# A change to a kernel

A Trainium2 kernel in Tile. Each change is traced through the code before it is run; then its result is given, and at the end why.

## The inputs

From the reference program:

~~~python
D_MODEL = 1024
BATCH = 1
SEQ = 512
DEPTH = 2
GRID_W = 64
CTX_LEN = 256
CHUNK = 128
A_GROUPS = 4
A_W = D_MODEL // 2
A_GROUP_DIM = A_W // A_GROUPS
B_HEAD_DIM = 64
B_W = D_MODEL // 2
B_HEADS = B_W // B_HEAD_DIM
WIN_H = 8
WIN_W = 16
MIX_IN = 2 * A_W + 3 * B_W
MIX_OUT = A_W + B_W
CONV_K = 31
CONV_W = D_MODEL
FFN = 4 * D_MODEL
N_EVEN = (DEPTH + 1) // 2
N_ODD = DEPTH // 2
EPS = 1e-6
NEG = -1e30
kernel_name = "hybrid_gmlp_natten_conformer_dit"
_drawn_inputs = setup_inputs
def setup_inputs(seed: int = 0) -> dict:
    key = jax.random.key(seed)
    ks = jax.random.split(key, 24)
    f32 = jnp.float32
    nrm = lambda k, shape, s: jax.random.normal(k, shape, f32) * s
    D = D_MODEL
    return {
        "x": nrm(ks[0], (BATCH, SEQ, D), 1.0),
        "c": nrm(ks[1], (BATCH, D), 1.0),
        "ctx": nrm(ks[2], (BATCH, CTX_LEN, D), 1.0),
        "c_ctx": nrm(ks[3], (D,), 1.0),
        "w_mod": nrm(ks[4], (DEPTH, D, 6 * D), 0.5 * D ** -0.5),
        "b_mod": nrm(ks[5], (DEPTH, 6 * D), 0.02),
        "norm_g": 1.0 + nrm(ks[6], (DEPTH, 2, D), 0.05),
        "w_in": nrm(ks[7], (N_EVEN, D, MIX_IN), D ** -0.5),
        "w_out": nrm(ks[8], (N_EVEN, MIX_OUT, D), MIX_OUT ** -0.5),
        "ln_v_g": 1.0 + nrm(ks[9], (N_EVEN, A_W), 0.05),
        "w_sp": nrm(ks[10], (N_EVEN, A_GROUPS, CHUNK, CHUNK), CHUNK ** -0.5),
        "b_sp": 1.0 + nrm(ks[11], (N_EVEN, A_GROUPS, CHUNK), 0.1),
        "rpb": nrm(ks[12], (N_EVEN, B_HEADS, 2 * WIN_H - 1, 2 * WIN_W - 1), 0.1),
        "w_pw1": nrm(ks[13], (N_ODD, D, 2 * CONV_W), D ** -0.5),
        "b_pw1": nrm(ks[14], (N_ODD, 2 * CONV_W), 0.02),
        "w_dw": nrm(ks[15], (N_ODD, CONV_K, CONV_W), CONV_K ** -0.5),
        "b_dw": nrm(ks[16], (N_ODD, CONV_W), 0.02),
        "ln_c_g": 1.0 + nrm(ks[17], (N_ODD, CONV_W), 0.05),
        "ln_c_b": nrm(ks[18], (N_ODD, CONV_W), 0.02),
        "w_pw2": nrm(ks[19], (N_ODD, CONV_W, D), CONV_W ** -0.5),
        "b_pw2": nrm(ks[20], (N_ODD, D), 0.02),
        "w_ff1": nrm(ks[21], (DEPTH, D, FFN), D ** -0.5),
        "w_ff2": nrm(ks[22], (DEPTH, FFN, D), FFN ** -0.5),
        "final_g": 1.0 + nrm(ks[23], (D,), 0.05),
    }
def setup_inputs(seed=0):
    import zlib
    import numpy as np
    out = dict(_drawn_inputs(seed))
    spreads = {}
    factors = {'ctx': 129.424,
     'ln_v_g': 7.194,
     'b_sp': 3.472,
     'rpb': 52.464,
     'b_pw1': 8.0,
     'b_dw': 8.0,
     'ln_c_g': 6.062,
     'ln_c_b': 28.23,
     'b_pw2': 8.0,
     'c_ctx': 8.0}
    for name, (base, spread) in spreads.items():
        noise = np.random.default_rng([zlib.crc32(name.encode()), seed]).standard_normal(out[name].shape)
        drawn = base * np.exp(spread * noise) if base else spread * noise
        out[name] = __import__('jax').numpy.asarray(drawn.astype(out[name].dtype))
    for name, factor in factors.items():
        out[name] = (out[name] * factor).astype(out[name].dtype)
    return out
~~~

## The kernel

This version passes the check below. Parts that the changes do not touch are left out, as marked.

~~~python
import math
from collections import deque
from contextlib import ExitStack
import numpy as np
import concourse.bass as bass
import concourse.tile as tile
from concourse import mybir
from concourse._compat import with_exitstack
F32 = mybir.dt.float32
F32R = mybir.dt.float32r
AF = mybir.ActivationFunctionType
ALU = mybir.AluOpType
AX = mybir.AxisListType
P = 128
D = 1024
KC = D // P
T = 512
TC = 256
H = T // 2
EPS = 1e-6
NEG = -1e30
CONV_K = 31
PAD = CONV_K // 2
VECTOR_CONV = (1, 2)
V_BMOD = 0
V_NG = V_BMOD + 96
V_FG = V_NG + 32
V_LNV = V_FG + 8
V_BPW1 = V_LNV + 4
V_WDW = V_BPW1 + 16
V_BDW = V_WDW + 8 * CONV_K
V_LCG = V_BDW + 8
V_LCB = V_LCG + 8
V_BPW2 = V_LCB + 8
NV = V_BPW2 + 8
C_ID = 0
C_HEAD = C_ID + P
C_TAP = C_HEAD + 2
C_MASK = C_TAP + 32
NC_ = C_MASK + 3 * 256
KSTART = [0, 8, 24, 32]
KKIND = [0, 1, 1, 2]
@with_exitstack
def body(ctx: ExitStack, tc: tile.TileContext, I: dict, out: bass.AP):
# ... lines 45 to 47 left out
    cp = ctx.enter_context(tc.tile_pool(name="consts", bufs=1))
    wp = ctx.enter_context(tc.tile_pool(name="weights", bufs=1))
    bp = ctx.enter_context(tc.tile_pool(name="blocks", bufs=1))
    pp = ctx.enter_context(tc.tile_pool(name="psum", bufs=8, space=bass.MemoryType.PSUM))
    uid = [0]
    def nm(s):
        uid[0] += 1
        return f"{s}_{uid[0]}"
    def bank():
        return pp.tile([P, 512], F32, tag="ps", name=nm("ps"))
    def blk(dt=F32, s="b"):
        return bp.tile([P, 512], dt, tag="blk", name=nm(s), bufs=18)
    def slot(dt=F32, cols=512, s="t"):
        return bp.tile([P, cols], dt, tag="tmp", name=nm(s), bufs=6)
    def small(cols=8, s="sm"):
        return bp.tile([P, cols], F32, tag="small", name=nm(s), bufs=24)
    HALVES = [(0, H), (H, T)]
    def mm3(ps, w, a, first, last):
        pe.matmul(ps, w[0], a[0], start=first, stop=False)
        pe.matmul(ps, w[1], a[0], start=False, stop=False)
        pe.matmul(ps, w[0], a[1], start=False, stop=last)
    def split(hi, lo, src, e=None, el=None):
        (e or act.copy)(hi, src)
        (el or dve).tensor_tensor(lo, src, hi.bitcast(F32), op=ALU.subtract)
    class Pieces:
        def __init__(self, parts):
            self.parts = parts
        def __getitem__(self, at):
            _, k, c = at
            return self.parts[k // 2][:, k % 2, c]
    class Weights:
        def __init__(self, srcs):
            self.srcs = srcs
            self.raws, self.his, self.extra = {}, {}, {}
            self.loaded = self.cut = self.used = self.freed = 0
        def load(self):
            n = self.loaded
            if n >= len(self.srcs):
                return
            self.loaded += 1
            t = wp.tile([P, KC, 256], F32, tag="raw", name=nm("raw"), bufs=2)
            sync.dma_start(t, self.srcs[n].rearrange("p (k c) -> p k c", c=256))
            self.raws[n] = t
        def piece(self, i, q, el=None):
            if q == 0:
                if i in self.extra:
                    parts = self.extra[i]()
                else:
                    hl = [wp.tile([P, KC, 256], F32R, tag=t, name=nm(t), bufs=2) for t in ("whi", "wlo")]
# ... lines 97 to 105 left out
        def pieces(self, n=1, el=None):
            for _ in range(n):
                i, q = divmod(self.cut, 4)
                held = sum(t not in self.extra for t in range(self.freed, i))
                if i >= self.loaded or (held > 1 and i not in self.extra):
                    return
                self.piece(i, q, el)
        def use(self):
            i = self.used
            self.used += 1
            while self.cut < 4 * (i + 1):
                before = self.cut
                self.pieces()
                assert self.cut > before
            return self.his.pop(i)
        def free(self):
            self.freed += 1
# ... lines 123 to 131 left out
    W = Weights([w_in[i] for i in (4, 5, 8, 9, 6, 7, 2, 3, 0, 1)] + [I["w_out"][i] for i in range(4)]
                + ff_srcs[0] + [I["w_pw1"][i] for i in range(8)] + [I["w_pw2"][i] for i in range(4)]
                + ff_srcs[1])
    aux = deque()
    def work(us):
        while aux and us > 0:
            queue = aux[0]
            cost, go = queue.popleft()
            go()
            us -= cost
            if not queue:
                aux.popleft()
            elif len(aux) > 1:
                aux[0], aux[1] = aux[1], aux[0]
    def steps(m, w, c, acts, evac, t0=0, t1=T, ks=range(KC), every=2):
        ks = list(ks)
        ps = bank()[:, : t1 - t0]
        for n, k in enumerate(ks):
            mm3(ps, (w[0][:, k, c : c + P], w[1][:, k, c : c + P]),
                (acts[k][0][:, t0:t1], acts[k][1][:, t0:t1]), n == 0, n == len(ks) - 1)
            if n % every == every - 1 and n < len(ks) - 1:
                yield
        run(evac(m, ps, t0, t1))
        yield
    def run(gen):
        for _ in gen or ():
            pass
    def together(ms, acts, evac, t0=0, t1=T, ks=range(KC), hook=None):
        ks = list(ks)
        pss = [bank()[:, : t1 - t0] for _ in ms]
        for n, k in enumerate(ks):
            a = acts[k][0][:, t0:t1], acts[k][1][:, t0:t1]
            for (m, w, c), ps in zip(ms, pss):
                pe.matmul(ps, w[0][:, k, c : c + P], a[0], start=n == 0, stop=False)
                pe.matmul(ps, w[1][:, k, c : c + P], a[0], start=False, stop=False)
            for (m, w, c), ps in zip(ms, pss):
                pe.matmul(ps, w[0][:, k, c : c + P], a[1], start=False, stop=n == len(ks) - 1)
            if hook:
                hook(n)
        return [lambda m=m, ps=ps: evac(m, ps, t0, t1) for (m, w, c), ps in zip(ms, pss)]
    def chunk(m, w, c, acts, evac, us, ks=range(KC), t0=0, t1=T, np_=2, el=None):
        ks = list(ks)
        ps = bank()[:, : t1 - t0]
        for n, k in enumerate(ks):
            mm3(ps, (w[0][:, k, c : c + P], w[1][:, k, c : c + P]),
                (acts[k][0][:, t0:t1], acts[k][1][:, t0:t1]), n == 0, n == len(ks) - 1)
        W.pieces(np_, el)
        work(us)
        run(evac(m, ps, t0, t1))
    ma = ExitStack()
    mpa = ma.enter_context(tc.tile_pool(name="mixer_a", bufs=1))
    def aslot(dt=F32, s="a"):
        return mpa.tile([P, 512], dt, tag="ablk", name=nm(s), bufs=12)
# ... lines 185 to 192 left out
    sp = st.enter_context(tc.tile_pool(name="start", bufs=1))
    wmA = []
    def graw():
        return wp.tile([P, 2048], F32, tag="graw", name=nm("graw"), bufs=1)
    def load_wmA(i):
        w = graw() if i == 0 else sp.tile([P, 2048], F32, name=f"wmA{i}")
        sync.dma_start(w, I["wmA"][i])
        wmA.append(w.rearrange("p (k n) -> p k n", k=4))
    vec = cp.tile([P, NV], F32, name="vec")
    sync.dma_start(vec, I["vec"])
    kon = cp.tile([P, NC_], F32, name="kon")
# ... lines 204 to 213 left out
    ones = cp.tile([P, P], F32, name="ones")
    pool.memset(ones, 1.0)
    epsc = cp.tile([P, 1], F32, name="epsc")
    pool.memset(epsc, EPS)
    expo = cp.tile([P, 16], F32, name="expo")
    pool.memset(expo, -0.5)
    def vcol(base, i, n=1):
        return vec[:, base + i : base + i + n]
    def preload(func):
        act.activation(small(1, "pre"), epsc, func)
    mods = {}
    class SumSq:
        def __init__(self, e=None):
            self.acc = self.late = None
            self.e = e or dve
        def add(self, src, t0, t1):
            if self.acc is None:
                self.acc = blk(s="acc")
                self.done = 0
            if self.done < t1:
# ... lines 234 to 241 left out
        def flush(self):
            if self.late:
                sq, t0, t1 = self.late
                self.e.tensor_tensor(self.acc[:, t0:t1], self.acc[:, t0:t1], sq, op=ALU.add)
                self.late = None
        def total(self, t0, t1):
            self.flush()
            self.ps = bank()[:, : t1 - t0]
            pe.matmul(self.ps, ones, self.acc[:, t0:t1], start=True, stop=True)
        def rstd(self, t0, t1):
            r = slot(cols=t1 - t0, s="rstd")
            act.activation(r, self.ps, AF.Sqrt, bias=epsc, scale=1.0 / D)
            dve.reciprocal(r, r)
            return r
    def gain(norm, s):
        t = small(8, "gs")
        dve.scalar_tensor_tensor(t, s, 1.0, vcol(V_NG, norm * 8, 8), op0=ALU.add, op1=ALU.mult)
        return t
# ... lines 260 to 271 left out
            def low(t=t, sh=sh, hi=hi, lo=lo, k=k):
                if alt(k):
                    pool.tensor_tensor(lo, t, hi.bitcast(F32), op=ALU.subtract)
                else:
                    dve.scalar_tensor_tensor(lo, t, sh, hi.bitcast(F32), op0=ALU.add, op1=ALU.subtract)
# ... lines 277 to 279 left out
    def pair(s="h"):
        return blk(F32R, s + "hi"), blk(F32R, s + "lo")
    sc = blk(s="sc")[:, : KC * 32].rearrange("p (k m) -> p k m", m=32)
    act.activation(sc, cc, AF.Silu)
    ss = SumSq()
# ... lines 285 to 291 left out
        before = sq
    preload(AF.Sqrt)
    cB = cp.tile([P, D], F32, name="cB")
# ... lines 295 to 298 left out
    def silu_rows(i):
        ps = bank()
        pe.matmul(ps, ones, dgs[i], start=True, stop=True)
        return ps
    modA, gsA = [], []
    def mod_products(f):
# ... lines 305 to 318 left out
        m = cp.tile([P, 2, 2, 2], F32, name=f"modA{f}")
        gs = cp.tile([P, 2, 2], F32, name=f"gsA{f}")
# ... lines 321 to 328 left out
    def colA(v, k):
        f, j = divmod(k, 2)
        return gsA[f][:, v, j : j + 1], modA[f][:, v, 0, j : j + 1]
    h = [pair() for _ in range(KC)]
    q0 = [bank() for _ in range(4)]
    def first_products(ks, ns=range(4)):
        for k in ks:
            for n in ns:
                w, c = wqk[n // 2], (n % 2) * P
                mm3(q0[n], (w[0][:, k, c : c + P], w[1][:, k, c : c + P]), h[k], k == 0, k == KC - 1)
    def first_operand(f):
        run(modulate([(x0[k], *colA(0, k), h[k][0], h[k][1]) for k in (2 * f, 2 * f + 1)], r0, lambda k: False))
    pbs = {}
    pm = mod_products(0)
# ... lines 343 to 393 left out
    for l, q in gemv_srcs:
        mods[(l, q)] = cp.tile([P, 8], F32, name=f"mod{l}{q}")
# ... lines 396 to 398 left out
    def gemv_load(i):
        if i < 40:
            if gpool[0] and i % 2:
                t = gpool[0].tile([P, 2048], F32, tag="graw2", name=nm("graw2"), bufs=1)
            else:
                t = graw()
            sync.dma_start(t, I["wmB"][i])
            gemv_tile[i] = t
    def gemv(j):
        i, e = divmod(j, 2)
        l, q = gemv_srcs[j // 8]
        wv = gemv_tile[i][:, e * D : (e + 1) * D]
        dve.tensor_tensor_reduce(
            out=wv, in0=wv, in1=cB, scale=1.0, scalar=vcol(V_BMOD, l * 48 + q * 8 + j % 8),
            op0=ALU.mult, op1=ALU.add, accum_out=mods[(l, q)][:, j % 8 : j % 8 + 1])
        if e:
            del gemv_tile[i]
            while gpool[1] < (i + 3 if gpool[0] else i + 2):
                gemv_load(gpool[1])
                gpool[1] += 1
    def queue_gemv(j0, j1):
        jobs = [(1.2, lambda j=j: gemv(j)) for j in range(j0, j1)]
        if aux:
            aux[0].extend(jobs)
        else:
            aux.append(deque(jobs))
    mix = ExitStack()
    mp = mix.enter_context(tc.tile_pool(name="mixer", bufs=1))
    def mslot(dt=F32, s="m"):
        return mp.tile([P, 512], dt, tag="mblk", name=nm(s), bufs=8)
    def perm(t):
        return t.rearrange("p (b r c) -> p r b c", b=8, r=8)
    def tok(t):
        return t.rearrange("p (r b c) -> p r b c", b=8, r=8)
    q_s, k_s, v_s = {}, {}, {}
    def evac_qk(m, ps, t0, t1):
        kind, p_ = m
        if kind == "q":
            t = slot(s="qt")
            act.activation(perm(t), tok(ps), AF.Copy, scale=0.125)
            pr = (aslot(F32R, "qh"), aslot(F32R, "ql"))
            split(pr[0], pr[1], t, dve.tensor_copy)
            q_s[p_] = pr
        else:
            t = slot(s="kt")
            act.copy(perm(t), tok(ps))
            pr = tuple(mp.tile([P, T + TC], F32R, tag="keys", name=nm(n), bufs=4) for n in ("kh", "kl"))
            split(pr[0][:, :T], pr[1][:, :T], t, dve.tensor_copy)
            k_s[p_] = pr
    def first_v():
        ts = [mp.tile([P, 512], F32R, tag="s", name=nm("w3"), bufs=4) for _ in range(4)]
        lo = wp.tile([P, 2048], F32R, tag="graw", name=nm("w3"), bufs=1)
        return [[t.rearrange("p (k c) -> p k c", c=256) for t in
                 (ts if e == 0 else [lo[:, 512 * q : 512 * q + 512] for q in range(4)])] for e in range(2)]
    W.extra[2] = first_v
    W.pieces(4, pool)
    first_products((6, 7))
    cs = SumSq()
    for k in range(KC):
        cs.add(ctile[k], 0, TC)
    cs.total(0, TC)
    rc = cs.rstd(0, TC)
    hc = []
    for k in range(KC):
        t = mslot(F32R, "hc")
        hc.append((t[:, :TC], t[:, TC:]))
    run(modulate([(ctile[k], *colA(1, k), hc[k][0], hc[k][1]) for k in range(KC)], rc, lambda k: k % 2 == 1))
    preload(AF.Exp)
    for n in range(4):
        evac_qk(("qk"[n % 2], n // 2), q0[n], 0, T)
    def ctx_k(p_, w, c):
        ps = bank()[:, :TC]
        for k in range(KC):
            mm3(ps, (w[0][:, k, c : c + P], w[1][:, k, c : c + P]), hc[k], k == 0, k == KC - 1)
            if k == 3:
                yield
        hi, lo = (t[:, T:] for t in k_s[p_])
        act.copy(hi, ps)
        dve.tensor_tensor(lo, ps, hi.bitcast(F32), op=ALU.subtract)
        yield
    def turn_v(m, t):
        v = mp.tile([P, 7, P], F32, tag="vtok", name=nm("vtok"), bufs=2)
        pa, pb = bank(), bank()
        for i in range(4):
            pe.transpose(pa[:, i * P : (i + 1) * P], t[:, i * P : (i + 1) * P], ident)
        for i in range(3):
            pe.transpose(pb[:, i * P : (i + 1) * P], t[:, i * P + 64 : (i + 1) * P + 64], ident)
        act.copy(v[:, 0:4, :].rearrange("p a b -> p (a b)"), pa)
        act.copy(v[:, 4:7, :].rearrange("p a b -> p (a b)"), pb[:, : 3 * P])
        v_s[m] = v
    later = deque()
    def evac_v(m, ps, t0, t1):
        t = aslot(s="vt")
        act.copy(perm(t), tok(ps))
        later.append(lambda: turn_v(m, t))
    def do_later():
        while later:
            later.popleft()()
    vc = [mp.tile([P, 512], F32, tag="vc", name=f"vc{i}", bufs=2) for i in range(2)]
    def ctx_v(i, w, n):
        ps = bank()[:, :256]
        for k in range(KC):
            hh, hl = hc[k][0][:, n * P : (n + 1) * P], hc[k][1][:, n * P : (n + 1) * P]
            pe.matmul(ps, hh, w[0][:, k, :], start=k == 0, stop=False)
            pe.matmul(ps, hl, w[0][:, k, :], start=False, stop=False)
            pe.matmul(ps, hh, w[1][:, k, :], start=False, stop=k == KC - 1)
            if k == 3:
                yield
        act.copy(vc[n][:, i * 256 : (i + 1) * 256], ps)
        yield
    def ctx_first():
        for i in range(2):
            yield from ctx_k(i, wqk[i], P)
            W.free()
    def values(i, between=tuple):
        w = W.use()
        for e in range(2):
            yield from steps(2 * i + e, w, e * P, h, evac_v)
        yield from between()
        yield from ctx_v(i, w, 0)
        yield from ctx_v(i, w, 1)
        W.free()
        if i == 0:
            do_later()
    def project(p_):
        w = W.use()
        yield from steps(("q", p_), w, 0, h, evac_qk)
        yield from steps(("k", p_), w, P, h, evac_qk)
        yield from ctx_k(p_, w, P)
        W.free()
    biases = mp.tile([P, 13, 256], F32, name="biases")
    pool.memset(biases[:, 12, :], 0.0)
    def load_bias(hd):
        rows = mp.tile([P, 280], F32, tag="rows", name=nm("rows"), bufs=2)
        src = I["rpb"]
        for b in range(2):
            sync.dma_start(
                rows[64 * b : 64 * b + 64, :265],
                bass.AP(src.tensor, src.offset + (7 - hd) * 465 + 8 * b, [[31, 8], [1, 8], [1, 265]]))
        return rows
    def head_bias(hd, rows):
        bt = biases[:, 3 * (hd % 4) : 3 * (hd % 4) + 3, :]
        for kind, sh in enumerate((0, -8, -16)):
            for b in range(2):
                o = 264 - 16 - sh - 16 * b
                back = bass.AP(rows.tensor, rows.offset + o, [rows.ap[0], [-8, 2], [-31, 8], [-1, 8]])
                dve.tensor_tensor(
                    bt[:, kind, 128 * b : 128 * b + 128].rearrange("p (b r c) -> p b r c", r=8, c=8),
                    back,
                    kon[:, C_MASK + kind * 256 + 128 * b : C_MASK + kind * 256 + 128 * b + 128].rearrange(
                        "p (b r c) -> p b r c", r=8, c=8),
                    op=ALU.add)
    gmv = mp.tile([P, 4, 4, 2], F32, name="gmv")
    gn, sg = {}, {}
    def gelu2(dst, ps, n):
        t = slot(cols=n, s="gelu")
        act.activation(t, ps, AF.Square, scale=math.sqrt(0.044715))
        dve.scalar_tensor_tensor(t, t, 1.0, ps, op0=ALU.add, op1=ALU.mult)
        act.activation(t, t, AF.Tanh, scale=math.sqrt(2.0 / math.pi))
        dve.scalar_tensor_tensor(dst, t, 1.0, ps, op0=ALU.add, op1=ALU.mult)
    def gate(i):
        w = W.use()
        for n in range(4):
            ps = bank()[:, :256]
            for k in range(KC):
                hh, hl = h[k][0][:, n * P : (n + 1) * P], h[k][1][:, n * P : (n + 1) * P]
                pe.matmul(ps, hh, w[0][:, k, :], start=k == 0, stop=False)
                pe.matmul(ps, hl, w[0][:, k, :], start=False, stop=False)
                pe.matmul(ps, hh, w[1][:, k, :], start=False, stop=k == KC - 1)
                if k == 3:
                    yield
            if i == 0:
                gn[n] = mslot(s="gn")
            gt = gn[n][:, i * 256 : (i + 1) * 256]
            gelu2(gt, ps, 256)
            for e in range(2):
                bs = small(6, "bs")
                dve.bn_stats(bs, gt[:, e * P : (e + 1) * P])
                dve.bn_aggr(gmv[:, n, 2 * i + e, :], bs)
            yield
        W.free()
    def gate_norm(i):
        sd = small(8, "gsd")
        dve.tensor_scalar(sd.rearrange("p (n e) -> p n e", e=2), gmv[:, :, 2 * i : 2 * i + 2, 1], 4 * EPS, None, op0=ALU.add)
        pool.tensor_tensor(sd, sd, expo[:, :8], op=ALU.pow)
        for n in range(4):
            for e in range(2):
                g = 2 * i + e
                (dve if i else pool).tensor_scalar(gn[n][:, g * P : (g + 1) * P], gn[n][:, g * P : (g + 1) * P],
                                  gmv[:, n, g, 0:1], sd[:, 2 * n + e : 2 * n + e + 1],
                                  op0=ALU.subtract, op1=ALU.mult)
    def spatial(gs):
        for g in gs:
            ps = bank()
            for n in range(4):
                pe.matmul(ps[:, n * P : (n + 1) * P], gn[n][:, g * P : (g + 1) * P], gate_in["wsp"][:, g, :],
                          start=True, stop=True)
            sg[g] = aslot(s="sg")
            dve.scalar_tensor_tensor(
                sg[g].rearrange("p (n q) -> p n q", q=P), ps.rearrange("p (n q) -> p n q", q=P),
                vcol(V_LNV, g), gate_in["bsp"][:, g : g + 1, :].to_broadcast([P, 4, P]), op0=ALU.mult, op1=ALU.add)
            yield
    def evac_u(m, ps, t0, t1):
        u = slot(s="u")
        gelu2(u, ps, T)
        dve.scalar_tensor_tensor(sg[m], sg[m], 0.5, u, op0=ALU.mult, op1=ALU.mult)
    def content():
        w = W.use()
        yield from steps(0, w, 0, h, evac_u)
        yield from spatial((2, 3))
        yield from steps(1, w, P, h, evac_u)
        W.free()
    units = [(p_, j) for p_ in range(4) for j in range(4)]
    sm, pts, po, yb, tot = {}, {}, {}, {}, {}
    def scores(u):
        p_, j = units[u]
        b0 = KSTART[j] // 8
        if j == 0:
            tot[p_] = mp.tile([P, 8], F32, tag="tot", name=nm("tot"), bufs=2)
        def keys(i, e):
            t = k_s[p_][i][64 * e : 64 * e + 64, :]
            return bass.AP(t.tensor, t.offset + b0 * 64, [t.ap[0], [T - b0 * 64, 2], [1, 256]])
        pss = [bank() for e in range(2)]
        for n, (a, b) in enumerate(((0, 0), (0, 1), (1, 0))):
            for e in range(2):
                pe.matmul(pss[e].rearrange("p (a b) -> p a b", b=256),
                          q_s[p_][a][64 * e : 64 * e + 64, j * P : (j + 1) * P], keys(b, e),
                          start=n == 0, stop=n == 2)
        res = []
        for e in range(2):
            hd = 2 * p_ + e
            s = mp.tile([P, 512], F32, tag="s", name=nm("s"), bufs=4)
            t = small(4, "st")
            kind = 3 * (hd % 4) + KKIND[j]
            dve.tensor_tensor_reduce(
                out=s.rearrange("p (a b) -> p a b", b=256), in0=pss[e].rearrange("p (a b) -> p a b", b=256),
                in1=biases[:, kind : 13 : 12 - kind, :], scale=-1.0, scalar=3e38,
                op0=ALU.add, op1=ALU.min, accum_out=t[:, 0:1])
            act.activation(s, s, AF.Exp, bias=t[:, 0:1], scale=-1.0, accum_out=tot[p_][:, 4 * e + j : 4 * e + j + 1])
            res.append(s)
        sm[u] = res
    def turn(u):
        pts[u] = []
        p_, j = units[u]
        if j == 3:
            dve.reciprocal(tot[p_], tot[p_])
        for e in range(2):
            s = sm[u][e]
            pt = bank()
            for i in range(4):
                pe.transpose(pt[:, i * P : (i + 1) * P], s[:, i * P : (i + 1) * P], ident)
            t = mp.tile([P, 512], F32, tag="pt", name=nm("pt"), bufs=2)
            act.copy(t, pt)
            pts[u].append(t)
        del sm[u]
    def weigh(u):
        p_, j = units[u]
        if j == 0:
            po[p_] = bank()
        b0 = KSTART[j] // 8
        i0 = b0 // 2 if b0 % 2 == 0 else 4 + b0 // 2
        for i in range(4):
            for e in range(2):
                hd = 2 * p_ + e
                lv = v_s[p_][:, i0 + i, e * 64 : e * 64 + 64] if i < 2 else vc[i - 2][:, hd * 64 : hd * 64 + 64]
                pe.matmul(po[p_][e * 64 : e * 64 + 64, j * P : (j + 1) * P], lv,
                          pts[u][e][:, i * P : (i + 1) * P], start=i == 0, stop=i == 3)
        del pts[u]
        if j == 3:
            pr = bank()
            for i in range(4):
                for e in range(2):
                    pe.matmul(pr[64 * e : 64 * e + 64, i * P : (i + 1) * P],
                              tot[p_][:, 4 * e + i : 4 * e + i + 1].to_broadcast([P, 64]), ident,
                              start=True, stop=True)
            rs = slot(s="rs")
            act.copy(rs, pr)
            b = aslot(s="yb")
            dve.tensor_tensor(tok(b), perm(po[p_]), perm(rs), op=ALU.mult)
            yb[p_] = b
    rows = {hd: load_bias(hd) for hd in range(2)}
    for n, _ in enumerate(values(0, ctx_first)):
        if n in (6, 8):
            head_bias(n // 2 - 3, rows.pop(n // 2 - 3))
        if n > 7:
            W.pieces(1, pool)
    gemv_load(0)
    queue_gemv(0, 24)
    gate_in = {}
    def filling():
        yield from values(1)
        yield from project(2)
        yield from project(3)
        for name, s in (("bsp", I["b_sp"].partition_broadcast(P)), ("wsp", I["w_spT"])):
            gate_in[name] = mslot(s=name).rearrange("p (g q) -> p g q", q=P)
            sync.dma_start(gate_in[name], s)
        yield from gate(0)
        gate_norm(0)
        yield from gate(1)
        gate_norm(1)
        yield from spatial((0, 1))
        yield from content()
    fill = filling()
    nfill = [0]
    def more(n):
        for _ in range(n):
            if next(fill, 1) is None:
                nfill[0] += 1
            W.pieces(1, pool)
    NU = len(units)
    for u in range(NU):
        p_, j = units[u]
        if p_ < 3 and j in (0, 1):
            rows[2 * p_ + 2 + j] = load_bias(2 * p_ + 2 + j)
        scores(u)
        more(1)
        if u >= 2:
            weigh(u - 2)
        more(1)
        p_, j = units[u]
        if u >= 1:
            turn(u - 1)
        if p_ < 3 and j in (2, 3):
            head_bias(2 * p_ + j, rows.pop(2 * p_ + j))
        more(1)
        work(1 if u in (10, 11) else 2 if u < 13 else 0)
        if u in (7, 11):
            later.popleft()()
        if u >= 8:
            more(1)
    weigh(NU - 2)
    turn(NU - 1)
    more(2)
    weigh(NU - 1)
    more(100)
    y = {}
    def operand(k):
        y[k] = pair(s="y")
        split(y[k][0], y[k][1], yb[k - 4] if k > 3 else sg[k], el=pool if k % 2 else dve)
    w = W.use()
    evs = together([(2, w, 0), (3, w, P)], h, evac_u, hook=lambda n: operand((4, 5, 6, 7, 0, 1)[n - 1]) if 0 < n < 7 else None)
    W.free()
    ev = iter(evs)
    next(ev)()
    W.pieces(1, pool)
    operand(2)
    W.pieces(1, pool)
    next(ev)()
    W.pieces(1, pool)
    operand(3)
    mix.close()
    ma.close()
    xp = ctx.enter_context(tc.tile_pool(name="stream", bufs=1))
    x = xp.tile([P, KC, T], F32, name="x")
    for i in range(2):
        sync.dma_start(x[:, 4 * i : 4 * i + 4, :], I["xT"][:, 4 * i : 4 * i + 4, :])
    def residual(gate, ss):
        def evac(m, ps, t0, t1):
            dve.scalar_tensor_tensor(x[:, m, t0:t1], ps, gate[:, m : m + 1], x[:, m, t0:t1],
                                     op0=ALU.mult, op1=ALU.add)
            if ss is not None:
                ss.add(x[:, m, t0:t1], t0, t1)
        return evac
    def norm_between(acts, evac, ss, norm, l, qs, qc, evac_next, ids, third, ks=range(KC),
                     between=lambda: None, staged=True):
        (a0, a1), (b0, b1) = HALVES
        hs = [pair() for _ in range(KC)]
        W.extra[W.used + 2] = third
        w = W.use()
        for i in range(2):
            chunk(4 + i, w, i * P, acts, evac, 0, ks, np_=4, el="both")
        W.free()
        gs = gain(norm, mods[(l, qc)])
        sh = mods[(l, qs)]
        w = W.use()
        def halves(t0, t1, r):
            return modulate([(x[:, k, t0:t1], gs[:, k : k + 1], sh[:, k : k + 1],
                              hs[k][0][:, t0:t1], hs[k][1][:, t0:t1]) for k in range(KC)], r,
                            lambda k: k % 2 == 1)
        def go(gen, n=1):
            for _ in range(n):
                next(gen, None)
        chunk(6, w, 0, acts, evac, 0, ks, a0, a1, 3, "both")
        seven = together([(7, w, P)], acts, evac, a0, a1, ks)[0]
        seven()
        W.pieces(1, pool)
        box = {}
        def hook(n):
            if n == 4:
                ss.total(a0, a1)
                box["a"] = halves(a0, a1, ss.rstd(a0, a1))
        six = together([(6, w, 0)], acts, evac, b0, b1, ks, hook)[0]
        ma_ = box["a"]
        go(ma_)
        six()
        go(ma_)
        seven = together([(7, w, P)], acts, evac, b0, b1, ks)[0]
        W.free()
        go(ma_, 2)
        seven()
        between()
        go(ma_)
        v0 = W.use()
        v1 = W.use()
        four = [(m, v, c) for m, v, c in zip(ids, (v0, v0, v1, v1), (0, P, 0, P))]
        def hook(n):
            if n == 1:
                ss.flush()
            if n == 3:
                ss.total(b0, b1)
                box["b"] = halves(b0, b1, ss.rstd(b0, b1))
            go(ma_)
            if n > 3:
                go(box["b"])
        ea = together(four, hs, evac_next, a0, a1, hook=hook)
        parts = []
        def hook(n):
            if n < 4 and staged:
                if n == 0:
                    parts.extend(e() for e in ea)
                for e in parts:
                    go(e)
            elif n < 4:
                ea[n]()
            go(box["b"])
            if n > 3:
                W.pieces(1, "both")
        eb = together(four, hs, evac_next, b0, b1, hook=hook)
        W.free()
        W.free()
        for e in eb:
            run(e())
            W.pieces(1)
        return hs
    preload(AF.Sqrt)
    ss = SumSq()
    order = [4, 5, 6, 7, 0, 1, 2, 3]
    res = residual(mods[(0, 2)], ss)
    w = W.use()
    evs = together([(0, w, 0), (1, w, P)], y, res, ks=order, hook=lambda n: W.pieces(n % 2, "both"))
    W.free()
    for e in evs:
        e()
    w = W.use()
    for i in range(2):
        chunk(2 + i, w, i * P, y, res, 0, order, el="both")
    W.free()
    def mlp(l, lead, us, tail):
        ff = ExitStack()
        if not l:
            gpool[0] = gs_.enter_context(tc.tile_pool(name="graw2", bufs=1))
        fp = ff.enter_context(tc.tile_pool(name=f"hidden{l}", bufs=1))
        ss = SumSq()
        hid, zbuf = {}, {}
        def evac1(m, ps, t0, t1):
            if m not in hid:
                hid[m] = tuple(fp.tile([P, T], F32R, tag="hid", name=nm("hid"), bufs=32) for _ in range(2))
            hi, lo = hid[m][0][:, t0:t1], hid[m][1][:, t0:t1]
            if t1 - t0 < T:
                if (m[1] % 2, t0) not in zbuf:
                    zbuf[m[1] % 2, t0] = fp.tile([P, T], F32, tag="hid", name=nm("z"), bufs=32)
                z = zbuf[m[1] % 2, t0][:, m[1] // 2 * H : m[1] // 2 * H + H]
            else:
                z = slot(s="z")
            act.activation(z, ps, AF.Relu)
            yield
            dve.tensor_tensor(z, z, z, op=ALU.mult)
            yield
            act.copy(hi, z)
            yield
            dve.tensor_tensor(lo, z, hi.bitcast(F32), op=ALU.subtract)
        def third():
            ts = [[fp.tile([P, T], F32R, tag="hid", name=nm("w3"), bufs=32) for _ in range(2)] for _ in range(4)]
            return [[t[e].rearrange("p (k c) -> p k c", c=256) for t in ts] for e in range(2)]
        h = lead(evac1, [(0, i) for i in range(4)], third)
        def ff1(g, i):
            w = W.use()
            for e in range(2):
                chunk((g, 2 * i + e), w, e * P, h, evac1, us)
            W.free()
        def ff2(g, i):
            acts = [hid[(g, k)] for k in range(KC)]
            w = W.use()
            ev = residual(mods[(l, 5)], ss if g == 3 else None)
            for e in range(2):
                chunk(2 * i + e, w, e * P, acts, ev, us)
            W.free()
        ff1(0, 2)
        ff1(0, 3)
        for g in range(1, 4):
            ff1(g, 0)
            n2 = 4 if g < 3 else 3
            for i in range(n2):
                ff2(g - 1, i)
            for i in range(1, 4):
                ff1(g, i)
            for i in range(n2, 4):
                ff2(g - 1, i)
        for i in range(2):
            ff2(3, i)
        r = tail([hid[(3, k)] for k in range(KC)], residual(mods[(l, 5)], ss), ss, ff, third)
        return r
    queue_gemv(24, 80)
    def free_gemv():
        ts = [wp.tile([P, 2048], F32R, tag="graw", name=nm("w3"), bufs=1),
              gpool[0].tile([P, 2048], F32R, tag="graw2", name=nm("w3"), bufs=1)]
        return [[t[:, 512 * q : 512 * q + 512].rearrange("p (k c) -> p k c", c=256) for q in range(4)]
                for t in ts]
    TP = T + 2 * PAD + 1
    cv = {}
    def conv_begin():
        conv = ExitStack()
        vp = conv.enter_context(tc.tile_pool(name="conv", bufs=1))
        cv["stack"], cv["vp"] = conv, vp
        wq = vp.tile([P, KC, 32], F32, name="wq")
        sync.dma_start(wq, I["w_taps"])
        cv["wq"] = wq
        cv["matrices"] = {}
        cv["y"], cv["g"], cv["y4"] = {}, {}, {}
    def evac_glu(m, ps, t0, t1):
        kind, c = m
        if kind == "g":
            sg = slot(cols=t1 - t0, s="sg")
            act.activation(sg, ps, AF.Sigmoid, bias=vcol(V_BPW1, 8 + c))
            cv["g"][c, t0] = sg
            return
        vp = cv["vp"]
        if c not in cv["y"]:
            yt = vp.tile([P, TP], F32, tag="ypad", name=nm("ypad"), bufs=6)
            pool.memset(yt[:, :PAD], 0.0)
            pool.memset(yt[:, PAD + T :], 0.0)
            cv["y"][c] = yt
        yt = cv["y"][c]
        dve.scalar_tensor_tensor(yt[:, PAD + t0 : PAD + t1], ps, vcol(V_BPW1, c), cv["g"].pop((c, t0)),
                                 op0=ALU.add, op1=ALU.mult)
        if t1 < T:
            return
        z = vp.tile([P, T], F32, name=nm("zc"), tag="zc", bufs=8)
        zs[c] = z
        if c in VECTOR_CONV:
            def tap(k):
                if k == 0:
                    dve.tensor_scalar(z, yt[:, 0:T], vcol(V_WDW, c * CONV_K), vcol(V_BDW, c),
                                      op0=ALU.mult, op1=ALU.add)
                else:
                    dve.scalar_tensor_tensor(z, yt[:, k : k + T], vcol(V_WDW, c * CONV_K + k), z,
                                             op0=ALU.mult, op1=ALU.add)
            jobs = [(0.7, lambda k=k: tap(k)) for k in range(CONV_K)]
            aux.append(deque(jobs + [(1.8, lambda: take(c))]))
        else:
            for g in range(4):
                y4 = vp.tile([P, T + 28], F32, tag="y4", name=nm("y4"), bufs=12)
                for u in range(4):
                    to, of = y4[32 * u : 32 * u + 32], yt[32 * g : 32 * g + 32, u : u + T + 28]
                    if c == 7 and 4 * g + u > 9:
                        act.copy(to, of)
                    else:
# ... lines 956 to 958 left out
    def conv_weights(c):
        n = (len(cv["matrices"]) - (7 in cv["matrices"])) % 2
        wd = cB if c == 7 else cv["wd"][:, n * 1024 : n * 1024 + 1024]
        wd = cv["matrices"][c] = wd.rearrange("p (a b) -> p a b", b=32)
        pool.tensor_tensor(
            wd, kon[:, C_TAP : C_TAP + 32].unsqueeze(1).to_broadcast([P, 32, 32]),
            cv["wq"][:, c].unsqueeze(2).to_broadcast([P, 32, 32]), op=ALU.mult)
    def conv_steps(c, t0, t1, stops=()):
        wd = cv["matrices"][c]
        ps = bank()[:, : t1 - t0]
        for k in range(8):
            if k in stops:
                yield
            for g in range(4):
                pe.matmul(ps[32 * g : 32 * g + 32, :], wd[:, g * 8 + k, :],
                          cv["y4"][c, g][:, 4 * k + t0 : 4 * k + t1], start=k == 0, stop=k == 7)
        act.activation(zs[c][:, t0:t1], ps, AF.Identity, bias=vcol(V_BDW, c))
        yield
    def conv_pe(c, t0=0, t1=T):
        run(conv_steps(c, t0, t1))
    def colsum(ps, t):
        pe.matmul(ps, ones, t, start=True, stop=True)
# ... lines 981 to 993 left out
    def conv_module(h):
        vp = cv["vp"]
        cv["sums"] = tuple(vp.tile([P, T], F32, name=nm("lsum")) for _ in range(2))
        cv["begun"] = False
        (a0, a1), (b0, b1) = HALVES
        def glu(c):
            w = W.use()
            chunk(("g", c), w, 0, h, evac_glu, 4.0)
            chunk(("a", c), w, P, h, evac_glu, 4.0)
            W.free()
# ... lines 1004 to 1008 left out
        def biased(ms):
            for m in ms:
                act.activation(x[:, m, :], x[:, m, :], AF.Identity, bias=bg[:, m : m + 1])
# ... lines 1012 to 1019 left out
        cv["m0"] = vp.tile([P, T], F32, name="m0")
# ... lines 1021 to 1036 left out
        preload(AF.Silu)
        work(100)
        conv_pe(5, b0, b1)
        take(5)
# ... lines 1041 to 1045 left out
        def sums(t0, t1):
            ps = bank()[:, :4]
            for i in range(4):
                b = t0 + i % 2 * P
                pe.matmul(ps[:, i : i + 1], (lsum, lsq)[i // 2][:, b : b + P], ones[:, :1], start=True, stop=True)
            q = small(8, "q")
            dve.tensor_scalar(q[:, 0:4], ps, 1.0 / D, None, op0=ALU.mult)
            dve.tensor_tensor(q[:, 4:6], q[:, 0:2], q[:, 0:2], op=ALU.mult)
            dve.scalar_tensor_tensor(q[:, 4:6], q[:, 2:4], EPS, q[:, 4:6], op0=ALU.add, op1=ALU.subtract)
            pool.tensor_tensor(q[:, 2:4], q[:, 4:6], expo[:, :2], op=ALU.pow)
            stat[t0] = q, vp.tile([P, T], F32, tag="mur", name=nm("mur"), bufs=2), bank()
        def stats(t0, n):
            q, r, ps = stat[t0]
            for i in (2 * n, 2 * n + 1):
                pe.matmul(ps[:, i * P : (i + 1) * P], q[:, i : i + 1].to_broadcast([P, P]), ident,
                          start=True, stop=True)
            act.copy(r[:, n * H : n * H + H], ps[:, n * H : n * H + H])
# ... lines 1063 to 1077 left out
        def go(gen, n=1):
            for _ in range(n):
                next(gen, None)
# ... lines 1081 to 1102 left out
        def hook(n):
            go(na)
            if n == 2:
                sums(b0, b1)
            if n == 3:
                stats(b0, 0)
            if n == 4:
                stats(b0, 1)
                cv["nb"] = normed(b0, b1)
            if n > 4:
                go(cv["nb"])
# ... lines 1114 to 1120 left out
        preload(AF.Sqrt)
        evB = together(four, ch, evac, b0, b1, hook=lambda n: W.pieces(1, "both") if n > 3 else None)
        W.free()
        W.free()
# ... lines 1125 to 1128 left out
    def lead0(evac, ids, third):
        return norm_between(y, res, ss, 1, 0, 3, 4, evac, ids, third, order)
    def tail0(acts, ev, ss, ff, third):
        while aux:
            work(1)
        def between():
            ff.close()
            conv_begin()
        return norm_between(acts, ev, ss, 2, 1, 0, 1, evac_glu, [("g", 0), ("a", 0), ("g", 1), ("a", 1)],
                            free_gemv, between=between, staged=False)
    h = mlp(0, lead0, 1.2, tail0)
    ch, ev, ssc = conv_module(h)
    def lead1(evac, ids, third):
        return norm_between(ch, ev, ssc, 3, 1, 3, 4, evac, ids, third)
    def tail1(acts, ev, ss, ff, third):
        (a0, a1), (b0, b1) = HALVES
        oa, ob = (wp.tile([P, KC, H], F32, tag="raw", name=nm("o"), bufs=2) for _ in range(2))
        def gained(ks, o=ob, t0=b0, t1=b1):
            for k in ks:
                act.activation(o[:, k, :], x[:, k, t0:t1], AF.Copy, scale=vcol(V_FG, k))
        def finish(ks, r):
            for k in ks:
                dve.scalar_tensor_tensor(oa[:, k, :], x[:, k, a0:a1], vcol(V_FG, k), r, op0=ALU.mult, op1=ALU.mult)
            sync.dma_start(out[:, ks[0] : ks[-1] + 1, a0:a1], oa[:, ks[0] : ks[-1] + 1, :])
# ... lines 1153 to 1159 left out
        gained((6, 7), oa, a0, a1)
        four = together([(4, w, 0)], acts, ev, b0, b1, hook=lambda n: ss.total(a0, a1) if n == 5 else None)[0]
        four()
        r = ss.rstd(a0, a1)
        finish((0, 1, 2), r)
        gained((4,))
        chunk(5, w, P, acts, ev, 0, t0=b0, t1=b1)
# ... lines 1167 to 1198 left out
def _layout(inp):
    g = {k: np.asarray(v) for k, v in inp.items()}
    f = np.float32
    def cols(v):
        return v.reshape(-1, P).T
    def wt(w):
        k, n = w.shape
        return w.reshape(k // P, P, n // 256, 256).transpose(2, 1, 0, 3).reshape(n // 256, P, (k // P) * 256)
# ... lines 1207 to 1236 left out
    kon[:, C_TAP : C_TAP + 32] = np.tile(np.eye(32), (4, 1))
# ... lines 1238 to 1254 left out
def kernel(**inputs):
# ... lines 1256 to 1259 left out
    for name, a in _layout(inputs).items():
        arrays[f"in_{name}_dram"] = a
        args[name] = nc.dram_tensor(f"in_{name}_dram", a.shape, mybir.dt.from_np(a.dtype), kind="ExternalInput").ap()
    out = nc.dram_tensor("out_0_dram", (P, KC, T), F32, kind="ExternalOutput").ap()
# ... lines 1264 to 1269 left out
~~~

## The check

Each version is built for the chip and then run in the instruction-level simulator with its race detector on. The run must end, and the outputs must be finite and agree with the reference within bounds. A version can fail by a data race, a semaphore race, a deadlock, NaN or inf, wrong values, a read of memory that it has not written, or a refusal by the build. The simulator fills memory that was never written with NaN and refuses most reads of bytes that still belong to an earlier tile. Tile gives a tile its slot at its first write; tiles of one tag take their slots in the order in which the code first writes them, while other ready work may be reordered; a deadlock over slots is found when the kernel is built.

## Change 1, to the kernel above

~~~diff
--- before.py
+++ after.py
@@ -624,6 +624,9 @@
                 pe.matmul(pss[e].rearrange("p (a b) -> p a b", b=256),
                           q_s[p_][a][64 * e : 64 * e + 64, j * P : (j + 1) * P], keys(b, e),
                           start=n == 0, stop=n == 2)
+        return lambda: soften(u, pss)
+    def soften(u, pss):
+        p_, j = units[u]
         res = []
         for e in range(2):
             hd = 2 * p_ + e
@@ -647,7 +650,7 @@
             pt = bank()
             for i in range(4):
                 pe.transpose(pt[:, i * P : (i + 1) * P], s[:, i * P : (i + 1) * P], ident)
-            t = mp.tile([P, 512], F32, tag="pt", name=nm("pt"), bufs=2)
+            t = blk(s="pt") if u % 2 else mp.tile([P, 512], F32, tag="pt", name=nm("pt"), bufs=2)
             act.copy(t, pt)
             pts[u].append(t)
         del sm[u]
@@ -706,29 +709,30 @@
                 nfill[0] += 1
             W.pieces(1, pool)
     NU = len(units)
-    for u in range(NU):
+    for u in range(0, NU, 2):
         p_, j = units[u]
-        if p_ < 3 and j in (0, 1):
-            rows[2 * p_ + 2 + j] = load_bias(2 * p_ + 2 + j)
-        scores(u)
-        more(1)
+        if p_ < 3 and j == 0:
+            for e in range(2):
+                rows[2 * p_ + 2 + e] = load_bias(2 * p_ + 2 + e)
+        left = [scores(u), scores(u + 1)]
         if u >= 2:
             weigh(u - 2)
+            weigh(u - 1)
+        left[0]()
         more(1)
-        p_, j = units[u]
-        if u >= 1:
-            turn(u - 1)
-        if p_ < 3 and j in (2, 3):
-            head_bias(2 * p_ + j, rows.pop(2 * p_ + j))
+        left[1]()
+        more(2 if u < 8 else 3)
+        turn(u)
+        if p_ < 3 and j == 2:
+            for e in range(2):
+                head_bias(2 * p_ + 2 + e, rows.pop(2 * p_ + 2 + e))
         more(1)
-        work(1 if u in (10, 11) else 2 if u < 13 else 0)
-        if u in (7, 11):
+        work(4 if u < 12 else 0)
+        turn(u + 1)
+        more(2 if u < 8 else 3)
+        if u in (6, 10):
             later.popleft()()
-        if u >= 8:
-            more(1)
     weigh(NU - 2)
-    turn(NU - 1)
-    more(2)
     weigh(NU - 1)
     more(100)
     y = {}
~~~

### Trace

1. Hunks in order.
 - `scores(u)` now ends after its matmuls and returns `lambda: soften(u, pss)`. `soften` owns tag "s" (4 bufs), `st`, `biases`, `tot` and `sm[u]`, and reads two "ps" banks.
 - `turn`: for odd u the two copies go to tag "blk" (18 bufs), for even u to "pt" (2 bufs).
 - The loop steps by 2. Moved are `load_bias` (tag "rows", 2), `head_bias`, `weigh`, `turn`, `more`, `work` and `later.popleft()`.
 - The tail loses `turn(NU - 1)` and `more(2)`.

2. Names in `soften`. It uses `p_, j = units[u]`, `pss`, `tot[p_]`, `biases`, `KKIND[j]`, `sm` and `small`; `b0` and `keys` stay in `scores`. Both u and `pss` are locals of the `scores` call, so each lambda keeps its own pair. `tot[p_]` is made in `scores` at j=0, before either lambda runs. No name is missing.

3. PSUM: do eight banks suffice? At an iteration's start `filling` may hold one open bank from `steps`, `gate`, `ctx_k` or `ctx_v`. The two `scores` calls add 4, making 5. `weigh(u - 2)` may open `po` (6). `weigh(u - 1)` at j=3 opens `pr` (7), then both `po` and `pr` are read and released. `left[0]()` frees two banks before the first `more`, `left[1]()` two more. Later `turn` takes one at a time, and `turn_v` takes two beside the fill bank and `po`. The peak is 7 of 8.

4. PSUM groups. Score banks have separate tiles per e, each with its own start and stop. In `po`, e=0 and e=1 lie on partitions 0-63 and 64-127, different quadrants, and each column block finishes before the next one's `start=i == 0`. The Trainium skill says that a start clears bits, not data, over the bank and quadrants written, so finished blocks survive. Doing `weigh(u - 2)` then `weigh(u - 1)` keeps block order.

5. Tag "s", 4 bufs. u=0: soften(0) and soften(1) take four. `first_v` had four under this tag for weight 2, whose readers are in `values(0, ctx_first)`, exhausted before the loop. `turn(0)` and `turn(1)` read all four before u=2 writes new ones. Middle trip u=8 and last trip u=14 behave alike. Full use, but no fifth tile in program order.

6. Tags "pt" and "blk". turn(0) takes both "pt" slots; weigh(0) at u=2 reads them before turn(2). turn(1) needs two "blk" slots. `h = [pair() for _ in range(KC)]` holds 16 of 18 through `content` and the last `together`. Other printed users are `sc`, the accumulators of `SumSq`, `y` and, in `norm_between`, `hs`. `cs.acc` ends at `cs.total(0, TC)`, and `sc` feeds the early modulation while `gemv` reads `cB`. So two slots remain, provided that the left-out lines 343 to 393 and `mod_products` keep no block; those cannot be judged. weigh(1) at u=2 comes before turn(3), so two are enough every trip.

7. Does `y` collide with the new "blk" tiles? The last are from turn(15), read by `weigh(NU - 1)` before `more(100)` and before `operand(4)` in the hook. Both slots are free again there. No SBUF is added, since shape [P, 512] and F32 match the existing tag.

8. Fill count. Old: 3 per unit for u<8 and 4 after, 24 + 32 = 56, then 2. New: 1+2+1+2=6 for four trips and 1+3+1+3=8 for four, again 24 + 32 = 56, then 100. Starts of trips fall at 0, 6, 12, 18, 24, 32, 40, 48.
 - `values(1)`: 4+4 for two `steps`, 2+2 for `ctx_v`: 12 yields.
 - `project(2)`: 4+4+2, reaching 22. scores(8) starts after 24, so `q_s[2]`, `k_s[2]` and its context part exist.
 - `project(3)` reaches 32; scores(12) starts after 40.
 Each `more` still pairs one `next(fill)` with one `W.pieces(1, pool)`, so `W.use` meets the same `cut`, `loaded` and `freed` values. The assertion in `use` cannot newly fire.

9. Key and query slots. "keys" has 4: pairs 0 and 1. `k_s[2]` is written at yield 20, in trip u=6; pair 0 was last read by scores(3) in trip u=2. `k_s[3]` is written at yield 30 in trip u=8; pair 1 ended with scores(7) in trip u=6. "ablk", 12 bufs: at u=8 there are q2 and q3 (4), one `vt`, yb0 and yb1: 7. At u=14, q3 (2), yb0-2 and up to four `sg` give 9, and yb3 comes afterward. It fits.

10. Values. `evac_v` for m=2 and m=3 appends at yields 4 and 8. The pops at the end of trips u=6 and u=10 therefore find them. weigh(8) runs in trip 10, after `v_s[2]`; weigh(12) in trip 14, after `v_s[3]`. "vtok" has two slots: `v_s[0]` ends at weigh(3) in trip 4, `v_s[1]` at weigh(7) in trip 8. Both end before their replacements are written.

11. Biases. Trip 0 loads rows for heads 2 and 3; trip 2 builds them; soften(4) reads them. Trip 4 loads 4 and 5, and trip 6 writes them over positions of heads 0 and 1, last read by soften(3). Trips 8 and 10 serve heads 6 and 7. Could the old rows block the new? Two rows are popped and read before two new ones load, so "rows" stays at two.

12. `tot`. soften fills columns 4e+j; `dve.reciprocal(tot[p_], tot[p_])` happens in `turn(u + 1)` at j=3, after `left[1]()` has filled j=3. All eight columns are written. weigh at j=3 reads the reciprocal in the next trip, or after the loop for p_=3. `tot[p_+2]` comes later than that read.

13. Gemv. Old loop: 11 calls of `work(2)` at 2 jobs plus 2 calls at 1 job, 24. New: `work(4)` subtracts 1.2 four times before going negative; six trips give 24. The queue of `queue_gemv(0, 24)` empties before `res = residual(mods[(0, 2)], ss)`. The graw load and use order within `gemv` is the same.

14. Tail. The last trip does turn(14) and turn(15); then weigh(14), weigh(15) and the rest of fill. `yb[3]` exists before `operand(7)`. The removed `turn(NU - 1)` has been performed in the loop, so nothing is missing and `del sm[u]` runs once per unit.

15. Weighing. Every count closes: banks 7 of 8, "s" 4 of 4, fill 56, gemv 24. The riskiest new access is the odd-unit copy into "blk", which has exactly two spare slots beside `h`; `weigh(u - 1)` ahead of `turn(u + 1)` closes its reuse. The remaining risk is a block held by a left-out line, which would show as a slot deadlock. The forecast is a pass.

Verdict before the run: it passes the check (chance of passing: 87 in 100).

### Result

The version passed the check.

## Why change 1 passed

A near version read memory that it had not written, or went out of bounds:

~~~text
RuntimeError: Attempt to read data for sbuf tensor mod04_416 (id: 92) accessed memory that's partially uninitialized
~~~

From that version to this one:

~~~diff
--- before.py
+++ after.py
@@ -728,5 +728,5 @@
                 head_bias(2 * p_ + 2 + e, rows.pop(2 * p_ + 2 + e))
         more(1)
-        work(2 if u == 10 else 4 if u < 12 else 0)
+        work(4 if u < 12 else 0)
         turn(u + 1)
         more(2 if u < 8 else 3)
~~~

The easiest place to break was the gemv work hidden in the unit loop. `queue_gemv(0, 24)` queues 24 jobs of cost 1.2, each writing one column of a `mods` tile. Halving the trips halves the `work` calls, so each must do more. `work(4)` runs four jobs (4, 2.8, 1.6, 0.4, -0.8). Trips u = 0, 2, 4, 6, 8 and 10 therefore run 24, the old total of 11 × 2 + 2 × 1.

The near version had `work(2 if u == 10 else 4 if u < 12 else 0)`: 5 × 4 + 2 = 22 jobs. Jobs 22 and 23, columns 6 and 7 of the third `gemv_srcs` entry, stayed queued. Up to `gs = gain(norm, mods[(l, qc)])` the printed chunks pass `us` = 0, which runs nothing. `lead0` gives l = 0 and qc = 4, so that line reads all eight columns of mod04, which fits "partially uninitialized". The list `gemv_srcs` is left out; that its third entry is (0, 4) is likely from the message. The deciding rule comes from the code: `work` runs a job only while `us > 0`, so a column exists only if enough calls precede its reader. The message confirms it.

Banks and slots also hold: 7 of 8 banks at the peak, and both `weigh` calls come before the next odd `turn`.

On a chip. No chip run of this version is shown, and a pass in the simulator leaves that open.

The trace in hindsight. The forecast was right. Step 13 decided it: the recount gives 24 jobs before the change and 24 after. It closed the risk at `residual(mods[(0, 2)], ss)` and did not follow the tighter case, the full read of mod04 in `gain`, which the near version hit. Step 15 ranked the "blk" copy as riskiest; the near run points instead at the job count. Step 6 rested on left-out lines for other "blk" holders; the passing build settles that no slot deadlock arises. The fill counts recount as 56, with 12, 22 and 32 yields after `values(1)`, `project(2)` and `project(3)`.

To carry over. When a loop that drains a cost-based job queue is given fewer trips, simulate the budget subtraction per call and check that the total number of jobs run covers every column before its first full read.
